# A change to a kernel

A Trainium2 kernel in raw Bass. Each change is traced through the code before it is run; then its result is given, and at the end why.

## The inputs

From the reference program:

~~~python
D_MODEL = 1024
BATCH = 1
SEQ = 512
DEPTH = 1
D_MIX = D_MODEL
D_A = D_MIX // 2
D_B = D_MIX - D_A
HEAD_DIM = 64
N_GROUPS_A = D_A // HEAD_DIM
N_GROUPS_B = D_B // HEAD_DIM
K_SHORT = 3
K_CONFORMER = 31
K_FFN = 3
D_FF = 2816
D_IN = 3 * D_A + 2 * D_B
RMS_EPS = 1e-6
LN_EPS = 1e-5
DEPTH_2 = 2
CHUNK = 64
N_MIXERS = 2
RET_HEADS = 4
RET_DK = D_MODEL // RET_HEADS
RET_DV = 2 * RET_DK
RET_QK = RET_HEADS * RET_DK
RET_VW = RET_HEADS * RET_DV
ROPE_BASE = 10000.0
ATT_HEADS = 16
ATT_DH = D_MODEL // ATT_HEADS
PAST_CHUNKS = 8
BAND_PAST = PAST_CHUNKS * CHUNK
BAND = (PAST_CHUNKS + 1) * CHUNK
MAX_REL = 256
REL_TABLE = MAX_REL + CHUNK
D_FF_2 = 4 * D_MODEL
EPS = 1e-6
_drawn_inputs = setup_inputs
def setup_inputs(seed=0):
    out = dict(first_inputs(seed))
    for name, value in second_inputs(seed + 1).items():
        if name != "x":
            out[name + "_2"] = value
    return out
def setup_inputs(seed=0):
    import zlib
    import numpy as np
    out = dict(_drawn_inputs(seed))
    spreads = {}
    factors = {'ln_b_b': 4.739,
     'ret_gn_g_2': 13.802,
     'att_rel_bias_2': 64.0,
     'mlp_norm_g_2': 4.615,
     'att_w_in_2': 3.485,
     'att_w_out_2': 3.43}
    for name, (base, spread) in spreads.items():
        noise = np.random.default_rng([zlib.crc32(name.encode()), seed]).standard_normal(out[name].shape)
        drawn = base * np.exp(spread * noise) if base else spread * noise
        out[name] = __import__('jax').numpy.asarray(drawn.astype(out[name].dtype))
    for name, factor in factors.items():
        out[name] = (out[name] * factor).astype(out[name].dtype)
    return out
~~~

## The kernel

This version passes the check below. Parts that the changes do not touch are left out, as marked.

~~~python
from contextlib import ExitStack
import concourse.bass as bass
from concourse import mybir
import numpy as np
F32 = mybir.dt.float32
F32R = mybir.dt.float32r
ALU = mybir.AluOpType
ACT = mybir.ActivationFunctionType
P = 128
SEQ = 512
D = 1024
KT = D // P
ST = SEQ // P
HALF = 128
FF = 2816
D_A = 512
TAPS = 31
PADC = TAPS // 2
UPW = SEQ + 2 * PADC
RET_HEADS = 4
ATT_HEADS = 16
# ... lines 22 to 37 left out
FIRST_TAP = [0, 0, TENSOR_TAPS, TENSOR_TAPS]
POOL_SQUARES = (5, 6, 7)
X_LOADS = 4
BY_KEY = [0, 640, 1024, 512]
BY_QUERY = [0, 1024, 128, 512]
PACKED = 1280
TURNED = ((4, 0, 512), (5, 512, 512), (6, 1024, 256))
SCORES = {0: (2, 0), 2: (2, 128), 3: (3, 0), 1: (2, 0)}
# ... lines 46 to 54 left out
class Counts:
# ... lines 56 to 60 left out
    def made(self, sem, k=1):
        self.of[sem].n += k
        self.latest = sem
        return k
    def next(self, sem, k=1):
        self.of[sem].n += k
        return self.of[sem].value()
    def now(self, sem):
        return self.of[sem].value()
# ... lines 70 to 73 left out
        before = [x.n for x in every]
# ... lines 75 to 85 left out
def build(nc, phases, x_in, w_in, w_out, w_gate, w_up, w_down, ret_w_in, ret_w_out, att_w_in,
# ... lines 87 to 90 left out
    with ctx:
        def sb(name, shape, dt=F32):
            return ctx.enter_context(nc.sbuf_tensor(name, shape, dt))
        x = sb("x", [P, KT, SEQ])
        xh = sb("xh", [P, KT, SEQ], F32R)
        xl = sb("xl", [P, KT, SEQ], F32R)
        hh = sb("hid_hi", [P, KT, SEQ], F32R)
        hl = sb("hid_lo", [P, KT, SEQ], F32R)
        raw = sb("raw", [P, 2, 2048])
        wh = sb("w_hi", [P, 2, 2048], F32R)
        wl = sb("w_lo", [P, 2, 2048], F32R)
        qh = sb("q_hi", [P, 2, SEQ], F32R)
        ql = sb("q_lo", [P, 2, SEQ], F32R)
        kh = sb("k_hi", [P, 2, SEQ], F32R)
        kl = sb("k_lo", [P, 2, SEQ], F32R)
        avh = sb("att_v_hi", [P, ST, 256], F32R)
# ... lines 107 to 121 stand in the diff
        ms, root, rc, t4 = (cols[:, 4 * k:4 * k + 4] for k in range(4))
        ms2, r1c = cols[:, 16:20], cols[:, 20:24]
        mv = cols[:, 24:32].rearrange("p (i c) -> p i c", c=2)
        mx, nmx, rs, rinv = (cols[:, 32 + 4 * k:36 + 4 * k] for k in range(4))
        bn = cols[:, 48:54]
        def part(at, *shape):
            n = int(np.prod(shape))
            v = work[:, at:at + n]
            return v if len(shape) == 1 else v.rearrange("p (a b) -> p a b", a=shape[0])
        upad, cacc, apad, gbuf, ybuf = (part(0, 4, UPW), part(2168, 4, SEQ), part(4216, 4, SEQ + 2),
                                        part(6272, 2, SEQ), part(7296, 2, SEQ))
        ln_squares = [apad[:, t, 0:SEQ] for t in range(4)]
        x_squares, ext = part(0, KT, SEQ), work[0:ATT_HEADS, 7296:7936]
        gpad, gconv, gact, hval = part(3072, 2, SEQ + 2), part(4100, 2, SEQ), part(5124, 2, SEQ), part(6148, 2, SEQ)
# ... lines 136 to 142 stand in the diff
            if isinstance(r, int):
                return prm[:, at + r:at + r + 1]
            return prm[:, bass.ds(r + at, 1)]
        sems = []
        def sem(name):
            sems.append(ctx.enter_context(nc.semaphore(name)))
# ... lines 149 to 158 left out
        hi_made = sem("hi_made")
        curve_made = sem("curve_made")
        to_hi = sem("to_hi")
# ... lines 162 to 165 left out
        scores_done = sem("scores_done")
# ... lines 167 to 169 left out
        p_ready = sem("p_ready")
        s_taken = sem("s_taken")
        o_copied = sem("o_copied")
        dve_step = sem("dve_step")
# ... lines 174 to 200 left out
        def _(sp):
            c = Counts(sp, sems)
            def load(matrix, k0, nk, c0, width):
# ... lines 204 to 209 left out
                src = matrix.rearrange("(k p) f -> p k f", p=P)[:, rows, wide]
                sp.dma_start(dst, src).then_inc(w_landed[slot], c.made(w_landed[slot], 16))
# ... lines 212 to 270 left out
        def _(pool):
            c = Counts(pool, sems)
            nc.gpsimd.memset(ones[:, :], 1.0).then_inc(ones_set, 1)
            def pair(i, first=False):
                for slot in range(2):
                    for half in range(2):
# ... lines 277 to 283 left out
                        cut = (slice(None), slot, slice(None), slice(HALF * half, HALF * (half + 1)))
# ... lines 285 to 289 left out
        def _(pe):
# ... lines 291 to 298 left out
            def unit8(rhs, nk=KT, fresh=None, slot=None, half=None, ahead=1, between=None):
# ... lines 300 to 306 left out
                for k in range(nk):
# ... lines 308 to 310 left out
                    mm = product(ps[:, c.unit.n % banks[0], :], a, [t[:, k, :] for t in rhs], k == 0, k == nk - 1)
                mm.then_inc(unit_done, c.made(unit_done))
                c.unit.n += 1
            def unit4(rhs, k0, ready=None, fresh=False, bank0=None):
# ... lines 315 to 318 left out
                for m, k in [(m, k) for tiles in ((0, 1, 2), (3,)) for m in range(2) for k in tiles]:
# ... lines 320 to 323 left out
                        bank = (2 * half if bank0 is None else bank0) + m
                        mm = product(ps[:, bank, :], a, [t[:, k0 + k, :] for t in rhs], k == 0, k == 3)
                mm.then_inc(unit_done, c.made(unit_done))
                c.unit.n += 1
            def unit_v(lhs):
# ... lines 329 to 332 left out
                for m in range(2):
                    s = 2 * half + m
                    for k in range(KT):
                        a = [t[:, k, P * s:P * (s + 1)] for t in lhs]
                        mm = product(ps[:, c.unit.n % banks[0], 256 * m:256 * (m + 1)], a, [t[:, k, :] for t in w],
                                     k == 0, k == KT - 1)
                mm.then_inc(unit_done, c.made(unit_done))
                c.unit.n += 1
            def column_sums(src, col=0):
                for i in range(ST):
                    mm = nc.tensor.matmul(ps[:, 4, col + i:col + i + 1], src[:, P * i:P * (i + 1)], ones[:, 0:1],
                                          start=True, stop=True, skip_group_check=True)
                return mm
            def stats(second=None):
                pe.wait_ge(stats_in, c.next(stats_in))
                mm = column_sums(ssq)
                if second is not None:
                    mm = column_sums(second, 4)
                mm.then_inc(stats_done, c.made(stats_done))
            def spread():
                pe.wait_ge(stats_in, c.next(stats_in))
                for i in range(ST):
                    mm = nc.tensor.matmul(ps[:, 5, P * i:P * (i + 1)], ones[:, :], diag[:, i, :],
                                          start=True, stop=True, skip_group_check=True)
                mm.then_inc(stats_done, c.made(stats_done))
            X, H = (xh, xl), (hh, hl)
            def unit_pair(rhs, nk=KT, order=None, ready=None, fresh=False, across=False, between=None):
                order = order or list(range(nk))
                late = nk // 2
                for part in (order[:-late], order[-late:]):
                    for n in range(2):
                        if between and n and part[0] != order[0]:
                            between()
                        first = part[0] == order[0]
# ... lines 367 to 373 left out
                        for k in part:
# ... lines 375 to 377 left out
                            mm = product(ps[:, (c.unit.n + n) % banks[0], :], a, [t[:, k, :] for t in rhs],
                                         k == order[0], k == order[-1])
                        if not first:
                            mm.then_inc(unit_done, c.made(unit_done))
# ... lines 382 to 387 left out
            for f in phases:
                if f == "mix":
                    first_units(order)
                    for u in range(4, MIX_UNITS):
                        unit8(X)
                        g = u - FIRST_TAP_UNIT
                        if g < 0:
                            continue
                        if g == 0:
# ... lines 397 to 403 stand in the diff
                    for t in range(4):
                        pe.wait_ge(conv_done, c.next(conv_done))
                        mm = nc.tensor.matmul(ps[:, 5, :], ones[:, :], cacc[:, t, :], start=t == 0, stop=t == 3,
                                              skip_group_check=True)
                    mm.then_inc(stats_done, c.made(stats_done))
# ... lines 409 to 430 left out
                if f == "ret":
                    def head(h, first=False):
# ... lines 433 to 442 left out
                        for j in range(ST):
                            n = SEQ - P * j
                            for t in range(2):
                                mm = product(ps[:, 4 + j, 0:n], [v[:, t, P * j:P * (j + 1)] for v in (kh, kl)],
                                             [v[:, t, P * j:SEQ] for v in (qh, ql)], t == 0, t == 1)
                            mm.then_inc(scores_done, c.made(scores_done))
# ... lines 449 to 452 left out
                        for i in range(ST):
                            if i >= 2:
                                pe.wait_ge(o_copied, c.next(o_copied))
                            for j in range(i + 1):
                                at = BY_KEY[j] + P * (i - j)
                                mm = product(ps[:, 6 + i % 2, :], [v[:, at:at + P] for v in (pth, ptl)],
                                             [v[:, 4 + j, :] for v in (hh, hl)], j == 0, j == i)
                            mm.then_inc(mixed_done, c.made(mixed_done))
# ... lines 461 to 463 left out
                        pe.wait_ge(p_ready, c.next(p_ready, 4))
                        for j in range(4):
                            for i in range(ST):
                                mm = nc.tensor.transpose(ps[:, 4 + j, P * i:P * (i + 1)],
                                                         o_sb[:, i, P * j:P * (j + 1)], ident[:, :])
                            mm.then_inc(turned, c.made(turned))
# ... lines 470 to 488 left out
                if f == "att":
# ... lines 490 to 495 left out
                    def scores(h, tiles):
                        if h % 2 == 0 and 0 in tiles:
                            pe.wait_ge(qk_ready, c.next(qk_ready, 2))
                        t, rows = h % 4 // 2, slice(64 * (h % 2), 64 * (h % 2) + 64)
                        for i in tiles:
                            bank, at = SCORES[i]
                            n = P * (i + 1)
                            if i == 0 and h:
                                pe.wait_ge(s_taken, ST * h)
                            if i == 1:
                                pe.wait_ge(s_taken, ST * h + 2)
                            mm = product(ps[:, bank, at:at + n], [v[rows, t, P * i:P * (i + 1)] for v in (qh, ql)],
                                         [v[rows, t, 0:n] for v in (kh, kl)], True, True)
                            if i != 0:
                                mm.then_inc(scores_done, c.made(scores_done))
                    def turn(h):
                        pe.wait_ge(p_ready, c.next(p_ready))
                        for bank, at, n in TURNED:
                            for j in range(ST):
                                if not at <= BY_KEY[j] < at + n:
                                    continue
# ... lines 517 to 523 stand in the diff
                            pe.wait_ge(hid_ready, c.next(hid_ready))
                        pe.wait_ge(pt_ready, c.next(pt_ready, len(TURNED)))
                        for j in range(ST):
                            t = h % 4 // 2
                            n = SEQ - P * j
                            mm = product(ps[:, 7, P * j:SEQ], [v[:, j, P * t:P * (t + 1)] for v in (avh, avl)],
                                         [v[:, BY_KEY[j]:BY_KEY[j] + n] for v in (pth, ptl)], j == 0, j == ST - 1)
                        mm.then_inc(mixed_done, c.made(mixed_done))
# ... lines 532 to 544 left out
                    for h in range(1, ATT_HEADS):
                        s, last_group = h % 4, h >= ATT_HEADS - 4
# ... lines 547 to 560 left out
                        if h + 1 < ATT_HEADS:
# ... lines 562 to 565 left out
                        if h + 1 < ATT_HEADS:
# ... lines 567 to 569 left out
                    mix(ATT_HEADS - 1)
# ... lines 571 to 579 left out
        def _(act):
# ... lines 581 to 586 left out
            act.dma_start(ident[:, :], ident_c).then_inc(c_landed, 16)
            act.dma_start(ext[:, 255:575], rel_bias).then_inc(ext_landed, 16)
            def convert(n=1):
                for _ in range(n):
# ... lines 591 to 596 left out
                    cut = (slice(None), slot, slice(None), slice(HALF * half, HALF * (half + 1)))
                    view = [t[:, :, :].rearrange("p s (k c) -> p s k c", c=256)[cut] for t in (wh, raw)]
                    nc.scalar.activation(view[0], view[1], ACT.Copy).then_inc(w_hi, c.made(w_hi))
            def after_unit():
                act.wait_ge(unit_done, c.next(unit_done))
                c.unit.n += 1
                convert()
# ... lines 604 to 606 left out
            def hi_of(dst, src):
                act.wait_ge(to_hi, c.next(to_hi))
                nc.scalar.activation(dst, src, ACT.Copy).then_inc(hi_made, c.made(hi_made))
            def prep(d, place, kind, name, row):
                act.wait_ge(x_added, c.next(x_added))
                if kind == "norm":
                    nc.scalar.activation(xh[:, d, :], x[:, d, :], ACT.Copy, scale=prow(name, row + d)).then_inc(hi_made, c.made(hi_made))
# ... lines 614 to 616 left out
                act.wait_ge(curve_made, c.now(curve_made))
                if kind == "final":
                    nc.scalar.activation(x[:, d, :], x[:, d, :], ACT.Copy, scale=prow(name, row + d)).then_inc(hi_made, c.made(hi_made))
                    return
                nc.scalar.activation(x[:, d, :], x[:, d, :], ACT.Copy, scale=prow("norm_final_g", d)).then_inc(act_step, c.made(act_step))
                act.wait_ge(act_step, c.now(act_step))
                nc.scalar.activation(xh[:, d, :], x[:, d, :], ACT.Copy, scale=prow(name, row + d)).then_inc(hi_made, c.made(hi_made))
                nc.scalar.activation(squares[:, 2 * (place % 2) + 1, :], x[:, d, :], ACT.Square).then_inc(curve_made, c.made(curve_made))
            def out_units8(prepare=None):
                for d in range(KT):
                    if prepare:
                        prep(d, d, *prepare)
                    after_unit()
            def out_units4(prepare=None):
                for n, d in enumerate(K4_ORDER):
                    if prepare:
                        prep(d, n, *prepare)
                    if n % 2:
                        after_unit()
            def taken():
                act.wait_ge(unit_taken, c.unit.value(1))
            def value_hi(dst, c0):
                act.wait_ge(unit_done, c.unit.value(1))
                u, half = c.unit.n, c.unit.n % 2
                for m in range(2):
                    s = 2 * half + m
                    last = nc.scalar.activation(dst[:, s, c0:c0 + 256], ps[:, u % banks[0], 256 * m:256 * (m + 1)],
                                                ACT.Copy, scale=rc[:, s:s + 1])
                last.then_inc(hi_made, c.made(hi_made))
            def load_bias(h):
                for p0, n in ((0, 448), (64, SEQ)):
                    act.dma_start(bias[p0:p0 + 64, h % 4, 0:n], bias_dram[h, p0:p0 + 64, 0:n]).then_inc(bias_landed[h % 4], 16)
            act.wait_ge(ones_set, 1)
            nc.scalar.activation(cols[:, 0:1], ones[:, 0:1], ACT.Copy).then_inc(act_step, c.made(act_step))
# ... lines 651 to 653 left out
            for d in range(KT):
                act.wait_ge(x_landed[d * X_LOADS // KT], 16)
                nc.scalar.activation(xh[:, d, :], x[:, d, :], ACT.Copy, scale=prow("norm_mix_g", d)).then_inc(
                    hi_made, c.made(hi_made))
# ... lines 658 to 663 left out
            rows = ext[:, 0:SEQ]
            skewed = bass.AP(rows.tensor, rows.offset + P - 1, [rows.ap[0], [-1, P], [1, SEQ]])
            act.dma_start(bias_dram, skewed).then_inc(ext_stored, 16)
            for f in phases:
                nxt = next_prep(f)
# ... lines 669 to 681 stand in the diff
                                nc.scalar.activation(gbuf[:, t, :], gbuf[:, t, :], ACT.Sigmoid).then_inc(curve_made, c.made(curve_made))
                        if u >= 16:
                            hi_of(hh[:, u - 16, :], ybuf[:, u % 2, :])
                    after_unit()
                    for t in range(4):
                        act.wait_ge(to_curve, c.next(to_curve))
                        nc.scalar.activation(ln_squares[t], cacc[:, t, :], ACT.Square).then_inc(curve_made, c.made(curve_made))
                    after_unit()
                    make_root()
                    after_unit()
                    for t in range(4):
                        act.wait_ge(to_curve, c.next(to_curve))
                        nc.scalar.activation(cacc[:, t, :], cacc[:, t, :], ACT.Silu, scale=prow("ln_b_g", t),
                                                   bias=prow("ln_b_b", t)).then_inc(act_step, c.made(act_step))
                        act.wait_ge(*c.own())
                        nc.scalar.activation(hh[:, 4 + t, :], cacc[:, t, :], ACT.Copy).then_inc(hi_made, c.made(hi_made))
                    after_unit()
                    out_units4(nxt)
                if f == "ffn":
                    for dst, src in ((cos, cos_c), (sin, sin_c), (decay, decay_c)) if "ret" in phases else ():
                        act.dma_start(dst, src).then_inc(tab_landed, 16)
                    def chunk(i, tiles=8, prepare=None, first=False):
                        for b in range(tiles // 2):
                            ahead = first and b == 0
                            if ahead:
                                after_unit()
                                after_unit()
                            for t in range(2):
                                if not ahead:
                                    after_unit()
                                act.wait_ge(to_curve, c.next(to_curve))
                                nc.scalar.activation(gact[:, t, :], gconv[:, t, :], ACT.Silu).then_inc(curve_made, c.made(curve_made))
                            for t in range(2):
                                after_unit()
# ... lines 716 to 721 left out
                if f == "ret":
                    def head(h, prepare=None):
                        for dst in (qh, kh):
                            after_unit()
                            after_unit()
# ... lines 727 to 737 left out
                        for j in range(ST):
                            act.wait_ge(to_hi, c.next(to_hi))
                            cut = slice(BY_KEY[j], BY_KEY[j] + SEQ - P * j)
                            nc.scalar.activation(pth[:, cut], ptf[:, cut], ACT.Copy).then_inc(hi_made, c.made(hi_made))
# ... lines 742 to 747 left out
                        for i in range(ST):
                            act.wait_ge(mixed_done, c.next(mixed_done))
                            nc.scalar.activation(o_sb[:, i, :], ps[:, 6 + i % 2, :], ACT.Copy).then_inc(o_copied, c.made(o_copied))
# ... lines 751 to 763 left out
                if f in ("mlp0", "mlp1"):
# ... lines 765 to 768 left out
                    def chunk(i, prepare=None, first=False):
                        for u in range(8):
                            for _ in range((2, 0, 1, 1, 1, 1, 1, 1)[u] if first else 1):
                                after_unit()
# ... lines 773 to 779 left out
                if f == "att":
# ... lines 781 to 786 left out
                    def qk_hi(n, later=0):
                        act.wait_ge(unit_taken, c.unit.value(-later))
                        dst = (qh, kh)[n % 2]
                        nc.scalar.activation(dst[:, n // 2, :], hval[:, n % 2, :], ACT.Copy).then_inc(hi_made, c.made(hi_made))
# ... lines 791 to 794 left out
                        value_hi(avh, 0)
                        act.wait_ge(unit_done, c.next(unit_done))
                        c.unit.n += 1
                        if n:
                            convert(2)
                    def exps(h):
# ... lines 801 to 811 stand in the diff
                            nc.scalar.activation(pth[:, at:at + n], ps[:, bank, 0:n], ACT.Copy).then_inc(hi_made, c.made(hi_made))
                    def mixed_hi(h):
                        rows = slice(64 * (h % 2), 64 * (h % 2) + 64)
                        act.wait_ge(mixed_done, c.next(mixed_done))
                        nc.scalar.activation(hh[rows, h // 2, :], ps[rows, 7, :], ACT.Copy).then_inc(hi_made, c.made(hi_made))
                    qk_done(0)
                    qk_done(1)
                    qk_hi(0, 1)
                    qk_hi(1)
                    for n in (2, 3):
                        qk_done(n)
                        qk_hi(n)
# ... lines 824 to 832 stand in the diff
                            qk_unit(3)
                            mixed_hi(h - 1)
# ... lines 835 to 840 stand in the diff
                            after_unit()
                        else:
                            qk_unit(s - 1)
                        mixed_hi(h - 1)
# ... lines 845 to 850 stand in the diff
                    out_units4(nxt)
            make_root()
        @block.vector
        def _(dve):
            c = Counts(dve, sems)
            V = nc.vector
            banks = [4]
            def bank():
                return ps[:, c.unit.n % banks[0], :]
            def refine(signal=dve_step):
                dve.wait_ge(curve_made, c.next(curve_made))
                V.reciprocal(rc, root).then_inc(dve_step, c.made(dve_step))
                dve.wait_ge(dve_step, c.now(dve_step))
                V.tensor_tensor(t4, rc, rc, ALU.mult).then_inc(dve_step, c.made(dve_step))
                dve.wait_ge(dve_step, c.now(dve_step))
                V.tensor_tensor(t4, t4, ms, ALU.mult).then_inc(dve_step, c.made(dve_step))
                dve.wait_ge(dve_step, c.now(dve_step))
                V.tensor_scalar(t4, t4, -0.5, 1.5, ALU.mult, ALU.add).then_inc(dve_step, c.made(dve_step))
                dve.wait_ge(dve_step, c.now(dve_step))
                V.tensor_tensor(rc, rc, t4, ALU.mult).then_inc(signal, c.made(signal))
                dve.wait_ge(signal, c.now(signal))
            def mean_square(n, eps):
                V.tensor_scalar(ms, ps[:, 4, 0:ST], 1.0 / n, eps, ALU.mult, ALU.add).then_inc(to_curve, c.made(to_curve))
            def diagonals(col, spread=True):
                for i in range(ST):
                    V.tensor_scalar(diag[:, i, :], ident[:, :], col[:, i:i + 1], None, ALU.mult).then_inc(
                        dve_step if i < ST - 1 else stats_in, c.made(dve_step if i < ST - 1 else stats_in))
# ... lines 878 to 884 left out
            def factor():
                spread_factor()
                V.tensor_copy(r_bc[:, :], ps[:, 5, :]).then_inc(dve_step, c.made(dve_step))
                dve.wait_ge(dve_step, c.now(dve_step))
            def input_lo(d, name, row):
                dve.wait_ge(hi_made, c.next(hi_made))
                V.scalar_tensor_tensor(xl[:, d, :], x[:, d, :], prow(name, row + d), xh[:, d, :].bitcast(F32),
                                       ALU.mult, ALU.subtract).then_inc(x_ready, c.made(x_ready))
            def start_sums(prepare, signal):
                if prepare[0] == "double":
                    V.memset(r_bc[:, :], 0.0).then_inc(dve_step, c.made(dve_step))
                V.memset(ssq[:, :], 0.0).then_inc(signal, c.made(signal))
            def next_input(d, place, prepare, signal, last):
                kind, name, row = prepare
                def add_squares(total, which, signal):
# ... lines 900 to 918 left out
            def out_units8(prepare=None):
                for d in range(KT):
                    dve.wait_ge(unit_done, c.next(unit_done))
                    signal = x_added if prepare else unit_taken
                    V.tensor_tensor(x[:, d, :], x[:, d, :], bank(), ALU.add).then_inc(signal, c.made(signal))
# ... lines 924 to 926 left out
            def out_units4(prepare=None, between=None):
                for n, d in enumerate(K4_ORDER):
# ... lines 929 to 932 left out
                    signal = x_added if prepare else ends
                    V.tensor_tensor(x[:, d, :], x[:, d, :], ps[:, 2 * half + m, :], ALU.add).then_inc(signal, c.made(signal))
# ... lines 935 to 948 left out
            def hid_lo(k, src):
                dve.wait_ge(hi_made, c.next(hi_made))
                V.tensor_tensor(hl[:, k, :], src, hh[:, k, :].bitcast(F32), ALU.subtract).then_inc(hid_ready, c.made(hid_ready))
            dve.wait_ge(p_landed, 16)
            for first in (0, 4):
# ... lines 954 to 956 left out
                for d in range(first, first + 4):
# ... lines 958 to 963 left out
                    signal = stats_in if d == KT - 1 else dve_step
# ... lines 965 to 974 left out
            for f in phases:
                nxt = next_prep(f)
                if f == "mix":
                    factor()
                    conv_at = list(FIRST_TAP)
                    def conv(pair, taps):
                        for _ in range(taps):
                            for t in (2 * pair, 2 * pair + 1):
# ... lines 983 to 986 left out
                                first, last = k == FIRST_TAP[t], k == TAPS - 1
                                dve.wait_ge(dve_step, c.of[dve_step].n - (0 if first or last else 1))
                                src, w = upad[:, t, k:k + SEQ], prow("conv_b_w", 4 * k + t)
                                signal = conv_done if last and t < 2 else dve_step
# ... lines 991 to 1000 left out
                    for j in range(2):
# ... lines 1002 to 1007 left out
                        for t in range(2):
                            dve.wait_ge(curve_made, c.next(curve_made))
                            u = upad[:, 2 * j + t, PADC:PADC + SEQ]
                            signal = u_ready if (j, t) == (1, 1) else dve_step
# ... lines 1012 to 1048 left out
                    def layer_norm(n):
                        if n == 0:
# ... lines 1051 to 1057 left out
                            for t in (2, 3):
                                dve.wait_ge(dve_step, c.now(dve_step))
                                dve.wait_ge(curve_made, c.next(curve_made))
                                signal = stats_in if t == 3 else dve_step
# ... lines 1062 to 1104 left out
                if f == "ret":
# ... lines 1106 to 1138 left out
                    def score_lo(j):
                        cut = slice(BY_KEY[j], BY_KEY[j] + SEQ - P * j)
# ... lines 1141 to 1143 left out
                    def head(h, prepare=None, first=False):
# ... lines 1145 to 1154 left out
                        for j in range(ST):
                            dve.wait_ge(scores_done, c.next(scores_done))
                            n = SEQ - P * j
                            cut = slice(BY_KEY[j], BY_KEY[j] + n)
                            dec = decay[:, h, 0:n] if isinstance(h, int) else \
                                decay[:, bass.ds(h, 1), 0:n].rearrange("p a b -> p (a b)")
                            V.tensor_tensor(ptf[:, cut], ps[:, 4 + j, 0:n], dec, ALU.mult).then_inc(to_hi, c.made(to_hi))
# ... lines 1162 to 1167 left out
                        for i in range(ST):
                            dve.wait_ge(o_copied, c.next(o_copied))
                            V.bn_stats(bn, o_sb[:, i, :]).then_inc(dve_step, c.made(dve_step))
                            dve.wait_ge(dve_step, c.now(dve_step))
                            V.bn_aggr(mv[:, i, :], bn).then_inc(dve_step, c.made(dve_step))
                            dve.wait_ge(dve_step, c.now(dve_step))
                        V.tensor_scalar(ms, mv[:, :, 1], EPS, None, ALU.add).then_inc(to_curve, c.made(to_curve))
                        refine_root()
                        for i in range(ST):
                            V.tensor_scalar(o_sb[:, i, :], o_sb[:, i, :], mv[:, i, 0:1], rc2[:, i:i + 1],
                                                 ALU.subtract, ALU.mult).then_inc(p_ready, c.made(p_ready))
                        scaled(sg[:, 1, :])
                        scaled(sg[:, 2, :])
                        def gated(j):
# ... lines 1182 to 1185 left out
                            V.scalar_tensor_tensor(sg[:, j, :], ps[:, 4 + j, :], g, sg[:, j, :], ALU.mult, ALU.mult).then_inc(to_hi, c.made(to_hi))
# ... lines 1187 to 1194 left out
                        if first:
                            for d in range(KT):
                                V.tensor_tensor(x[:, d, :], x[:, d, :], ssq[:, :], ALU.mult).then_inc(dve_step, c.made(dve_step))
                            dve.wait_ge(dve_step, c.now(dve_step))
                        out_units4(prepare)
                    rc2 = t4
                    def refine_root():
                        dve.wait_ge(curve_made, c.next(curve_made))
                        V.reciprocal(rc2, root).then_inc(dve_step, c.made(dve_step))
                        dve.wait_ge(dve_step, c.now(dve_step))
                        V.tensor_tensor(ms2, rc2, rc2, ALU.mult).then_inc(dve_step, c.made(dve_step))
                        dve.wait_ge(dve_step, c.now(dve_step))
                        V.tensor_tensor(ms2, ms2, ms, ALU.mult).then_inc(dve_step, c.made(dve_step))
                        dve.wait_ge(dve_step, c.now(dve_step))
                        V.tensor_scalar(ms2, ms2, -0.5, 1.5, ALU.mult, ALU.add).then_inc(dve_step, c.made(dve_step))
                        dve.wait_ge(dve_step, c.now(dve_step))
                        V.tensor_tensor(rc2, rc2, ms2, ALU.mult).then_inc(dve_step, c.made(dve_step))
                        dve.wait_ge(dve_step, c.now(dve_step))
                    def value_lo(hi, lo, c0):
                        dve.wait_ge(unit_done, c.next(unit_done))
                        dve.wait_ge(hi_made, c.next(hi_made))
                        half = c.unit.n % 2
                        for m in range(2):
                            s = 2 * half + m
                            signal = unit_taken if m else dve_step
                            V.scalar_tensor_tensor(lo[:, s, c0:c0 + 256], bank()[:, 256 * m:256 * (m + 1)], rc[:, s:s + 1],
                                                        hi[:, s, c0:c0 + 256].bitcast(F32), ALU.mult, ALU.subtract).then_inc(signal, c.made(signal))
# ... lines 1222 to 1226 left out
                if f in ("mlp0", "mlp1"):
                    if f == "mlp0" and "att" in phases:
                        V.memset(bias[0:64, :, 448:512], MASKED).then_inc(dve_step, c.made(dve_step))
                    def chunk(i, prepare=None):
                        for u in range(8):
# ... lines 1232 to 1234 left out
                            V.scalar_tensor_tensor(h, bank(), 0.0, r_bc[:, :], ALU.max, ALU.mult).then_inc(unit_taken, c.made(unit_taken))
                            dve.wait_ge(unit_taken, c.now(unit_taken))
                            c.unit.n += 1
                            V.tensor_tensor(h, h, h, ALU.mult).then_inc(to_hi, c.made(to_hi))
# ... lines 1239 to 1245 left out
                if f == "att":
                    banks[0] = 2
                    factor()
                    def value_lo():
                        dve.wait_ge(unit_done, c.next(unit_done))
                        dve.wait_ge(hi_made, c.next(hi_made))
                        half = c.unit.n % 2
                        for m in range(2):
                            s = 2 * half + m
                            signal = unit_taken if m else dve_step
                            V.scalar_tensor_tensor(avl[:, s, :], bank()[:, 256 * m:256 * (m + 1)], rc[:, s:s + 1],
                                                        avh[:, s, :].bitcast(F32), ALU.mult, ALU.subtract).then_inc(signal, c.made(signal))
                        c.unit.n += 1
                    def qk_unit(n):
                        hi, lo = ((qh, ql), (kh, kl))[n % 2]
                        scaled(hval[:, n % 2, :], scale=0.125 if n % 2 == 0 else 1.0)
                        dve.wait_ge(hi_made, c.next(hi_made))
                        dve.wait_ge(*c.own())
# ... lines 1264 to 1275 stand in the diff
                            return
                        dve.wait_ge(*c.own())
# ... lines 1278 to 1289 stand in the diff
                            cut = slice(at, at + n)
                            V.tensor_tensor(ptl[:, cut], ps[:, bk, 0:n], pth[:, cut].bitcast(F32), ALU.subtract).then_inc(pt_ready, c.made(pt_ready))
                    def mixed_lo(h):
                        rows = slice(64 * (h % 2), 64 * (h % 2) + 64)
                        dve.wait_ge(hi_made, c.next(hi_made))
                        V.tensor_tensor(hl[rows, h // 2, :], ps[rows, 7, :], hh[rows, h // 2, :].bitcast(F32),
                                             ALU.subtract).then_inc(hid_ready, c.made(hid_ready))
                    def out_narrow(n):
                        dve.wait_ge(unit_done, c.next(unit_done))
                        for m in range(2):
                            d = K4_ORDER[2 * n + m]
# ... lines 1301 to 1306 stand in the diff
                    banks[0] = 2
                    value_lo()
                    maxima(0)
                    normalise(0)
                    value_lo()
                    maxima(1)
                    probs_lo()
                    normalise(1)
                    for h in range(1, ATT_HEADS):
                        s, last_group = h % 4, h >= ATT_HEADS - 4
# ... lines 1317 to 1329 left out
                        if h + 1 < ATT_HEADS:
                            maxima(h + 1, (0, 2, 3))
                        mixed_lo(h - 1)
                        if h + 1 < ATT_HEADS:
                            maxima(h + 1, (1,))
                        probs_lo()
                        if h + 1 < ATT_HEADS:
                            normalise(h + 1)
                    out_narrow(3)
                    mixed_lo(ATT_HEADS - 1)
                    banks[0] = 4
                    out_units4(nxt)
            dve.wait_ge(hi_made, c.next(hi_made, KT))
            spread_factor()
            for n in range(KT):
                V.tensor_tensor(x[:, n, :], x[:, n, :], ps[:, 5, :], ALU.mult).then_inc(out_ready, 1)
# ... lines 1346 to 1348 left out
def constants():
# ... lines 1350 to 1357 left out
    return {"ident": np.eye(P, dtype=f), "cos": np.cos(angle).astype(f), "sin": np.sin(angle).astype(f),
# ... lines 1359 to 1384 left out
~~~

## The check

Each version is built for the chip and then run in the instruction-level simulator with its race detector on. The run must end, and the outputs must be finite and agree with the reference within bounds. A version can fail by a data race, a semaphore race, a deadlock, NaN or inf, wrong values, a read of memory that it has not written, or a refusal by the build. The simulator fills memory that was never written with NaN and refuses most reads of bytes that still belong to an earlier tile.

## Change 1, to the kernel above

~~~diff
--- before.py
+++ after.py
@@ -107,15 +107,20 @@
         avl = sb("att_v_lo", [P, ST, 256], F32R)
         pth = sb("probs_t_hi", [P, PACKED], F32R)
         ptl = sb("probs_t_lo", [P, PACKED], F32R)
+        with nc.sbuf_tensor("below_split_probs", [P, 3328], F32), \
+                nc.sbuf_tensor("split_probs", [P, 2 * PACKED], F32R) as split:
+            pass
         work = sb("work", [P, 8448])
+        ph, pl = split[:, 0:PACKED], split[:, PACKED:2 * PACKED]
         r_bc = sb("r_bc", [P, SEQ])
         ssq = sb("ssq", [P, SEQ])
         sq = sb("sq", [P, SEQ])
         ident = sb("ident", [P, P])
+        ident_r = sb("ident_r", [P, P], F32R)
         ones = sb("ones", [P, P])
         prm = sb("prm", [P, N_ROWS])
         cols = sb("cols", [P, 64])
-        tap_w = sb("tap_w", [P, 4, 2, P])
+        tap_w = sb("tap_w", [P, 3, 2, P])
         ps = ctx.enter_context(nc.psum_tensor("ps", [P, 8, SEQ], F32))
         bias_dram = nc.dram_tensor("bias_by_query", (ATT_HEADS, P, SEQ), F32).ap()
         diag = sq[:, :].rearrange("p (i c) -> p i c", i=ST)
@@ -136,7 +141,7 @@
         cos, sin, decay = part(0, SEQ), part(512, SEQ), part(1024, RET_HEADS, SEQ)
         sg, o_sb, ptf = part(3072, 4, SEQ), part(5120, ST, SEQ), part(7168, PACKED)
         squares = part(5124, 4, SEQ)
-        bias, probs = part(0, 4, SEQ), part(2048, 2, PACKED)
+        bias, probs = part(0, 4, SEQ), part(2048, PACKED)
         def prow(name, r):
             at, n = ROWS[name]
             assert r < n if isinstance(r, int) else True
@@ -397,7 +402,7 @@
                             pe.wait_ge(u_ready, 1)
                         pe.wait_ge(taps_made, c.next(taps_made))
                         for m in range(2):
-                            mm = nc.tensor.matmul(ps[:, 6 + m, :], tap_w[:, g % 4, m, :], upad[:, 2 + m, g:g + SEQ],
+                            mm = nc.tensor.matmul(ps[:, 6 + m, :], tap_w[:, g % 3, m, :], upad[:, 2 + m, g:g + SEQ],
                                                   start=g == 0, stop=g == TENSOR_TAPS - 1, skip_group_check=True)
                     mm.then_inc(taps_done, c.made(taps_done))
                     unit4(H, 0, ready=hid_ready, fresh=True)
@@ -517,7 +522,10 @@
                                 for i in range(j, ST):
                                     src = BY_QUERY[i] + P * j
                                     o = BY_KEY[j] - at + P * (i - j)
-                                    mm = nc.tensor.transpose(ps[:, bank, o:o + P], probs[:, h % 2, src:src + P], ident[:, :])
+                                    nc.tensor.matmul(ps[:, bank, o:o + P], ph[:, src:src + P], ident_r[:, :],
+                                                     start=True, stop=False, skip_group_check=True)
+                                    mm = nc.tensor.matmul(ps[:, bank, o:o + P], pl[:, src:src + P], ident_r[:, :],
+                                                          start=False, stop=True, skip_group_check=True)
                             mm.then_inc(turned, c.made(turned))
                     def mix(h):
                         if h:
@@ -669,13 +677,13 @@
                 if f == "mix":
                     make_root()
                     for u in range(MIX_UNITS):
+                        after_unit()
                         g = u - FIRST_TAP_UNIT + 2
                         if 0 <= g < TENSOR_TAPS:
                             for m in range(2):
-                                last = nc.scalar.activation(tap_w[:, g % 4, m, :], ident[:, :], ACT.Copy,
+                                last = nc.scalar.activation(tap_w[:, g % 3, m, :], ident[:, :], ACT.Copy,
                                                             scale=prow("conv_b_w", 4 * g + 2 + m))
                             last.then_inc(taps_made, c.made(taps_made))
-                        after_unit()
                         if u in (3, 7):
                             for t in range(2):
                                 act.wait_ge(unit_taken, c.unit.value(t - 1))
@@ -801,11 +809,17 @@
                         act.wait_ge(to_curve, c.next(to_curve))
                         for i in range(ST):
                             cut = slice(BY_QUERY[i], BY_QUERY[i] + P * (i + 1))
-                            last = nc.scalar.activation(probs[:, h % 2, cut], probs[:, h % 2, cut], ACT.Exp,
+                            last = nc.scalar.activation(probs[:, cut], probs[:, cut], ACT.Exp,
                                                         bias=nmx[:, i:i + 1], accum_out=rs[:, i:i + 1])
                         last.then_inc(curve_made, c.made(curve_made))
                         if h + 4 < ATT_HEADS:
                             load_bias(h + 4)
+                    def weights_hi():
+                        act.wait_ge(to_hi, c.next(to_hi))
+                        for i in range(ST):
+                            cut = slice(BY_QUERY[i], BY_QUERY[i] + P * (i + 1))
+                            nc.scalar.activation(ph[:, cut], probs[:, cut], ACT.Copy, scale=rinv[:, i:i + 1]).then_inc(
+                                hi_made, c.made(hi_made))
                     def probs_hi():
                         for bank, at, n in TURNED:
                             act.wait_ge(turned, c.next(turned))
@@ -824,9 +838,11 @@
                     c.of[turned].n = turned_before_att
                     v_unit(0)
                     exps(0)
+                    weights_hi()
                     v_unit(1)
                     probs_hi()
                     exps(1)
+                    weights_hi()
                     for h in range(1, ATT_HEADS):
                         s, last_group = h % 4, h >= ATT_HEADS - 4
                         if s == 0:
@@ -835,6 +851,7 @@
                             v_unit(0)
                             probs_hi()
                             exps(h + 1)
+                            weights_hi()
                             v_unit(1)
                             continue
                         if last_group:
@@ -845,6 +862,8 @@
                         if h + 1 < ATT_HEADS:
                             exps(h + 1)
                         probs_hi()
+                        if h + 1 < ATT_HEADS:
+                            weights_hi()
                     after_unit()
                     mixed_hi(ATT_HEADS - 1)
                     banks[0] = 4
@@ -1264,12 +1283,14 @@
                         V.tensor_tensor(lo[:, n // 2, :], hval[:, n % 2, :], hi[:, n // 2, :].bitcast(F32), ALU.subtract).then_inc(qk_ready, c.made(qk_ready))
                     def maxima(h, tiles=SCORES):
                         dve.wait_ge(bias_landed[h % 4], 32 * (h // 4 + 1))
+                        if h:
+                            dve.wait_ge(p_ready, c.now(p_ready))
                         for i in tiles:
                             bk, at = SCORES[i]
                             n = P * (i + 1)
                             if i != 2:
                                 dve.wait_ge(scores_done, c.next(scores_done))
-                            V.tensor_tensor_reduce(probs[:, h % 2, BY_QUERY[i]:BY_QUERY[i] + n], ps[:, bk, at:at + n],
+                            V.tensor_tensor_reduce(probs[:, BY_QUERY[i]:BY_QUERY[i] + n], ps[:, bk, at:at + n],
                                                         bias[:, h % 4, SEQ - n:SEQ], 1.0, MASKED, ALU.add, ALU.max,
                                                         mx[:, i:i + 1]).then_inc(s_taken, c.made(s_taken))
                         if 1 not in tiles:
@@ -1278,12 +1299,14 @@
                         V.tensor_scalar(nmx, mx, -1.0, None, ALU.mult).then_inc(to_curve, c.made(to_curve))
                     def normalise(h):
                         dve.wait_ge(curve_made, c.next(curve_made))
-                        V.reciprocal(rinv, rs).then_inc(dve_step, c.made(dve_step))
-                        dve.wait_ge(dve_step, c.now(dve_step))
+                        V.reciprocal(rinv, rs).then_inc(to_hi, c.made(to_hi))
+                        dve.wait_ge(to_hi, c.now(to_hi))
                         for i in range(ST):
                             cut = slice(BY_QUERY[i], BY_QUERY[i] + P * (i + 1))
                             signal = p_ready if i == ST - 1 else dve_step
-                            V.tensor_scalar(probs[:, h % 2, cut], probs[:, h % 2, cut], rinv[:, i:i + 1], None, ALU.mult).then_inc(signal, c.made(signal))
+                            dve.wait_ge(hi_made, c.next(hi_made))
+                            V.scalar_tensor_tensor(pl[:, cut], probs[:, cut], rinv[:, i:i + 1], ph[:, cut].bitcast(F32),
+                                                   ALU.mult, ALU.subtract).then_inc(signal, c.made(signal))
                     def probs_lo():
                         for bk, at, n in TURNED:
                             dve.wait_ge(hi_made, c.next(hi_made))
@@ -1301,6 +1324,7 @@
                             signal = unit_taken if m else dve_step
                             V.tensor_tensor(x[:, d, :], x[:, d, :], ps[:, m, :], ALU.add).then_inc(signal, c.made(signal))
                         c.unit.n += 1
+                    V.tensor_copy(ident_r[:, :], ident[:, :]).then_inc(dve_step, c.made(dve_step))
                     banks[0] = 4
                     for n in range(4):
                         qk_unit(n)
~~~

### Trace

1. The diff, in order.
- Buffers: a freed block `below_split_probs` (3328 fp32) and `split_probs` (2560, F32R) are opened and closed before `work`. `ph`, `pl` are its halves. `ident_r` is new, and `tap_w` shrinks from 4 slots to 3.
- `probs` loses its second slot: `part(2048, PACKED)`.
- PE mix: tap slot `g % 3`.
- PE `turn`: one transpose becomes two matmuls, `ph` then `pl`, against `ident_r`, in banks 4, 5, 6.
- ACT mix: `after_unit()` moves ahead of the tap writes.
- ACT att: `exps` uses the single `probs`; new `weights_hi` waits `to_hi` once and increments `hi_made` four times; it is called after `exps(0)`, after `exps(1)`, in the `s == 0` branch, and after `probs_hi` in the others.
- DVE att: `maxima` gains a `p_ready` wait; `normalise` signals `to_hi`, takes four `hi_made`, writes `pl`; `ident_r` is copied at the start.

2. Where do `ph` and `pl` lie? The two temporaries close before `work` opens, so with stack allocation `work` starts where `below_split_probs` started. `split` is then `work[3328:5888]`: `ph` at 3328..4608, `pl` at 4608..5888. In att, `bias` is 0..2048, `probs` 2048..3328, and `hval` 6148..7172. Nothing overlaps. Both temporaries together take 23,552 bytes, under the 33,792 of `work`. Net space is +512 for `ident_r` and -1024 for `tap_w`, so it falls. The allocator's code is not printed; a handle used after its block closes is the remaining unknown.

3. Do other phases collide with that range? `squares = part(5124, 4, SEQ)` overlaps `pl` in 5124..5888, and `gconv`, `gact`, `sg`, `o_sb` belong to earlier phases. Squares are written by ACT with `curve_made` and summed by DVE before att's `factor()`. DVE then writes `pl` itself, and ACT writes `ph` only after `to_hi` from DVE. At the end, `out_units4(nxt)` may write squares again: ACT has passed `probs_hi` for head 15, which waits three `turned`, so PE has finished reading `pl`. Ordered at both ends.

4. Tap ring. ACT at unit u writes g = u - F + 2 into slot g % 3, where F is `FIRST_TAP_UNIT`. The slot held tap g - 3, which PE uses after `unit8` number (g - 3) + F = u - 1 and before unit u's matmuls. ACT has now run `after_unit()` for u, so `unit_done` of unit u is met. The Trainium skill's TensorE page states that MATMULs start and complete in program order, so tap g - 3 has been read. Example: g = 3 is written at u = F + 1, while tap 0 ran after unit F. Under the old order, three slots would not have sufficed; the moved line closes it.

5. Can the move deadlock? PE needs tap g after unit g + F; ACT makes it after unit g + F - 2. PE reaches that unit needing only taps through g - 1 before it. The last tap is made two units early as well. No cycle.

6. `turn`. `ph[:, src:src + P]` is stationary, F32R, 128 columns; `ident_r` moves 128 columns; the output is `ph.T`, then `pl.T` is added. `start=True` clears bits over the whole bank, but earlier blocks of that bank are already finished and only bits are cleared, so their data stays. The second matmul follows immediately and adds on its own columns. Both operands are F32R and the output is fp32 in PSUM. The value is hi + residual, as precise as the other split products.

7. Who writes `ident_r`? `V.tensor_copy(ident_r[:, :], ident[:, :])` runs on DVE before any `qk_unit`. PE first reads it after `p_ready`, which DVE raises far later, past waits on its own increments. `ident` was already read by DVE in `diagonals`. Closed.

8. Head 0 by hand. `maxima(0)` writes `probs`, then `to_curve`. `exps(0)` exponentiates in place, then `curve_made`. `normalise(0)` waits for it, writes `rinv`, raises `to_hi`. `weights_hi` waits `to_hi`; since DVE had waited `curve_made`, ACT's own exponentials are complete too. It writes four `ph` cuts, one `hi_made` each. DVE takes them one by one and writes `pl[:, cut]` from `probs * rinv - ph`, all SBUF on the same partitions with a [P,1] scalar. The last raises `p_ready`. PE's wait covers `ph` through DVE's `hi_made` waits, and `pl` directly.

9. Does the `hi_made` order agree? ACT at startup: `v_unit(0)` 1, weights 4, `v_unit(1)` 1, `probs_hi` 3, weights 4. DVE: `value_lo` 1, `normalise(0)` 4, `value_lo` 1, `probs_lo` 3, `normalise(1)` 4. Equal. A middle trip, h = 6: ACT gives `qk_unit`, `mixed_hi(5)` 1, `exps(7)`, `probs_hi` 3, weights 4; DVE takes `mixed_lo(5)` 1, `probs_lo` 3, `normalise(7)` 4. At h = 15 both guards drop the weights. For `s == 0`, ACT gives `v_unit(0)`, `probs_hi`, `exps`, weights, `v_unit(1)`; DVE's matching lines 1317 to 1329 are left out and are not guessed at.

10. Is one `probs` slot enough? `maxima(h+1)` overwrites it. Its last readers for head h are `weights_hi`, consumed through `hi_made` in `normalise(h)`, and DVE's own subtraction, covered by `dve.wait_ge(p_ready, c.now(p_ready))`. PE no longer reads `probs`. With h = 0 there is no earlier head, and the prior phase's data there is behind `factor()`.

11. Reuse of `ph`, `pl`, `rinv`. `weights_hi` for h+1 follows `probs_hi` for h, which waited all three `turned`; at startup `probs_hi()` likewise precedes the second `weights_hi`. DVE writes `pl` for h+1 after `probs_lo` for h, whose `hi_made` came after `turned`. `rinv` is rewritten only after the previous four `hi_made`. Banks 4 to 6 are rewritten after `p_ready` of h+1, later than both evacuations. Each wait names the right producer.

12. Circular waits? `weights_hi(h+1)` needs `normalise(h+1)`, which needs `exps(h+1)` and `probs_lo(h)`; those need ACT's `exps` and `probs_hi`, both earlier on ACT. `to_hi` is one per head on both sides in the printed att code. No cycle appears.

13. Weighing: no printed fault remains. The riskiest new access is the overwrite of `ph` by `weights_hi` while PE may still transpose; `act.wait_ge(turned, c.next(turned))` in the preceding `probs_hi` closes it. The residual risks are the closed-block alias and the unseen `s == 0` DVE lines. The forecast is a pass.

Verdict before the run: it passes the check (chance of passing: 82 in 100).

### Result

The version passed the check.

## Why change 1 passed

A near version failed with a data race:

~~~text
RaceCondition: Single-core race (core 0)
WRITE(work) without proper synchronization with prior op READ(work) which is DVE instruction #972, but this WRITE is only synchronized with DVE instructions through #971.
[cut]
~~~

From that version to this one:

~~~diff
--- before.py
+++ after.py
@@ -1285,5 +1285,5 @@
                         dve.wait_ge(bias_landed[h % 4], 32 * (h // 4 + 1))
                         if h:
-                            dve.wait_ge(p_ready, h)
+                            dve.wait_ge(p_ready, c.now(p_ready))
                         for i in tiles:
                             bk, at = SCORES[i]
~~~

The single `probs` slot is the weak point. `maxima(h)` writes `probs[:, BY_QUERY[i]:...]` while the last `V.scalar_tensor_tensor(pl[:, cut], probs[:, cut], ...)` of `normalise(h - 1)` may still be reading. ACT's reads are covered by the four `hi_made` waits in that `normalise`; DVE's own last read is covered by `dve.wait_ge(p_ready, c.now(p_ready))`, since that read raises `p_ready`.

The near version waited for `h` instead. Within attention alone, `p_ready` stands at `h` after `normalise(h - 1)`, so the two waits would be identical. They differ only because the count carries over: the `ret` head raises `p_ready` four times, 16 for `RET_HEADS = 4`. Waits for 1 to 15 are then met early, and at `maxima(1)` nothing holds the first write.

The message fits: `WRITE(work)` against a `READ(work)` by DVE #972, ordered only through #971. Likely #972 is the `i = 0` subtraction and the write is `maxima`'s `tensor_tensor_reduce`; the message names neither. The rule for this write after a read comes from the message; the Trainium skill's VectorE page states the like only for a read after a write on the same engine.

The tap ring holds because `after_unit()` now precedes the slot write.

On a chip. No chip run of this version is shown, and a pass in the simulator leaves that open.

The trace in hindsight. The forecast was right. Step 10 decided it, quoting the `p_ready` wait that covers DVE's own read of `probs`. It did not ask whether `p_ready` starts from zero; `c.now` makes that harmless.

Step 11's "`rinv` is rewritten only after the previous four `hi_made`" is true but covers only ACT; DVE's own last read of `rinv` is covered by the same `p_ready` wait. Step 13 ranks the `ph` overwrite above the `probs` overwrite, where the near version broke.

Step 3 on the squares and step 9 on the `s == 0` branch rest partly on left-out lines. In the simulator, the pass settles the closed-block alias of step 2 and the unseen order of step 9.

To carry over. When a double buffer becomes single, check that the rewriting instruction waits for the last reader even on its own engine. Check too that an absolute wait value includes counts the semaphore carries over from earlier phases.
